# A change to a kernel

A Trainium2 kernel in raw Bass. Each change is traced through the code before it is run; then its result is given, and at the end why.

## The inputs

From the reference program:

~~~python
D_MODEL = 1024
BATCH = 1
SEQ = 512
DEPTH = 1
DEC_BATCH = 1
DEC_SEQ = 64
PAST_LEN = 512
CHUNK = 64
HEAD_DIM = 64
A_HEADS = 8
A_KV_HEADS = 2
A_GROUP = A_HEADS // A_KV_HEADS
WINDOW = 128
WIN_CHUNKS = WINDOW // CHUNK
B_HEADS = 4
D_FF = 2816
ROPE_THETA = 10000.0
RMS_EPS = 1e-6
Q_BLOCK = 128
A_Q_COLS = A_HEADS * HEAD_DIM
A_KV_COLS = A_KV_HEADS * HEAD_DIM
B_QK_COLS = 2 * B_HEADS * HEAD_DIM
B_V_COLS = B_HEADS * 2 * HEAD_DIM
IN_COLS = A_Q_COLS + 2 * A_KV_COLS + 2 * B_QK_COLS + B_V_COLS
MIX_WIDTH = A_Q_COLS + B_V_COLS
SCALE = HEAD_DIM ** -0.5
NEG = -1e30
kernel_name = "hybrid_swa_sink_diff_attn_macaron_step"
~~~

The reference program's inputs, by name, type and shape:

~~~text
x_prompt: float32 [1, 512, 1024]
x_sample: float32 [1, 64, 1024]
cache_a_k: float32 [1, 1, 128, 2, 64]
cache_a_v: float32 [1, 1, 128, 2, 64]
cache_b_k: float32 [1, 1, 512, 8, 64]
cache_b_v: float32 [1, 1, 512, 4, 128]
ffn1_norm: float32 [1, 1024]
ffn1_w_gate: float32 [1, 1024, 2816]
ffn1_w_up: float32 [1, 1024, 2816]
ffn1_w_down: float32 [1, 2816, 1024]
mix_norm: float32 [1, 1024]
w_in: float32 [1, 1024, 2304]
attn_sinks: float32 [1, 8]
lambda_q1: float32 [1, 64]
lambda_k1: float32 [1, 64]
lambda_q2: float32 [1, 64]
lambda_k2: float32 [1, 64]
subln_norm: float32 [1, 128]
w_out: float32 [1, 1024, 1024]
ffn2_norm: float32 [1, 1024]
ffn2_w_gate: float32 [1, 1024, 2816]
ffn2_w_up: float32 [1, 1024, 2816]
ffn2_w_down: float32 [1, 2816, 1024]
final_norm: float32 [1024]
~~~

## The kernel

This version passes the check below. Parts that the changes do not touch are left out, as marked.

~~~python
import concourse.bass as bass
import numpy as np
from concourse import mybir
from contextlib import ExitStack
FP32 = mybir.dt.float32
FP32R = mybir.dt.float32r
ALU = mybir.AluOpType
ACT = mybir.ActivationFunctionType
AX = mybir.AxisListType
P = 128
D_MODEL, D_FF = 1024, 2816
SEQ, DEC = 512, 64
TOK = SEQ + DEC
HALF = TOK // 2
CHUNK, HEAD = 64, 64
PAST, A_PAST = 512, 128
KD = D_MODEL // P
KF = D_FF // P
KF_HALF = KF // 2
PAIRS = 4
B_HEADS = 4
SEQ_TILES = SEQ // P
TOK_TILES = SEQ_TILES + 1
V_COLS = 640
V_HALF = V_COLS // 2
V_K = KD // 2
SLOT = KF_HALF * P
RAW_SLOTS, SPLIT_SLOTS = 4, 2
EPS = 1e-6
NEG = -1e30
SCALE = HEAD ** -0.5
LAM_INIT = 0.2
BANK = 512
TILES = ["ka", "qa0", "qa1", "qa2", "qa3"] + [f"{n}b{h}" for h in range(B_HEADS) for n in "kq"]
V_BLOCKS = 4
FFN_BLOCKS = 2 * KF + 2 * KD
W_V = FFN_BLOCKS
W_TILES = W_V + V_BLOCKS
W_OUT = W_TILES + len(TILES)
W_FFN2 = W_OUT + KD
BLOCKS = W_FFN2 + FFN_BLOCKS
def block_width(w):
    if W_V <= w < W_TILES:
        return V_K * V_HALF
    for first in (0, W_FFN2):
        if first + 2 * KF <= w < first + FFN_BLOCKS:
            return KF_HALF * P
    return KD * P
def make_schedule():
    units, rounds = [], []
    for t in range(PAIRS):
        units += [("A", t, 0), ("A", t, 1), ("As", t, 0)]
    for h in range(B_HEADS):
        units += [("Bs", h, 0)] + [("B", h, i) for i in range(SEQ_TILES)] + [("L", h, 0)]
    events, done = [], [0]
    def fill(n):
        for _ in range(n):
            if done[0] < len(TILES) * KD:
                events.append(("k", done[0] // KD, done[0] % KD))
                done[0] += 1
    def need(n):
        kind, t, _ = units[n]
        last = TILES.index(f"qa{t}" if kind[0] == "A" else f"qb{t}")
        while done[0] < (last + 1) * KD:
            fill(1)
    scored = [n for n, u in enumerate(units) if u[0] != "L"]
    need(0)
    events.append(("S", 0))
    fill(2)
    late = None
    for at, n in enumerate(scored):
        kind = units[n][0]
        if at + 1 < len(scored):
            need(scored[at + 1])
            events.append(("S", scored[at + 1]))
        events.append(("N", n))
        for part in range(2 if kind == "A" else 1):
            r = len(rounds)
            rounds.append((n, part))
            events.append(("T", r))
            if r:
                events.append(("O", r - 1))
            if late is not None and r - late[1] >= 2:
                events.append(("L", late[0]))
                late = None
            fill(2 if kind[0] == "A" else 3)
        if kind == "B" and units[n][2] == SEQ_TILES - 1:
            late = (n + 1, len(rounds) - 1)
    events.append(("O", len(rounds) - 1))
    events.append(("L", late[0]))
    return units, rounds, events
UNITS, ROUNDS, EVENTS = make_schedule()
def hybrid_step(nc, a, o):
    stack = ExitStack()
    with stack:
        def sb(name, shape, dt=FP32, where=stack):
            return where.enter_context(nc.sbuf_tensor(name, shape, dt))
        def sem(name):
            return stack.enter_context(nc.semaphore(name))
        res = sb("res", [P, KD, TOK])
        u_hi = sb("u_hi", [P, KD, TOK], FP32R)
        u_lo = sb("u_lo", [P, KD, TOK], FP32R)
        raw = [sb(f"raw{s}", [P, SLOT]) for s in range(RAW_SLOTS)]
        w_hi = [sb(f"w_hi{s}", [P, SLOT], FP32R) for s in range(SPLIT_SLOTS)]
        w_lo = [sb(f"w_lo{s}", [P, SLOT], FP32R) for s in range(SPLIT_SLOTS)]
        rrow = sb("rrow", [P, TOK])
        sq = sb("sq", [P, TOK])
        ssq = sb("ssq", [P, TOK])
        ones = sb("ones", [P, P])
        eps = sb("eps", [P, 1])
        gains = sb("gains", [P, 4, KD])
# ... lines 112 to 117 left out
            def am(name, shape, dt=FP32):
                return sb(name, shape, dt, att_mem)
# ... lines 120 to 151 left out
        acc = stack.enter_context(nc.psum_tensor("acc", [P, 8, BANK], FP32))
        NORM_BANK = 4
# ... lines 154 to 160 left out
        block_used = sem("block_used")
# ... lines 162 to 167 left out
        res_ready = sem("res_ready")
# ... lines 169 to 181 left out
        x_out = sem("x_out")
# ... lines 183 to 191 left out
        exp_done = sem("exp_done")
# ... lines 193 to 202 left out
        mix_ready = sem("mix_ready")
# ... lines 204 to 208 left out
        def norms_u(phase):
            return KD * phase
        T_BANK, O_BANK = 6, 7
        V_BANK = [4, 5, 6, 7, 0]
        def tile_users(b):
            name = TILES[b]
            return [n for n, u in enumerate(UNITS) if u[0] != "L" and (
                name == "ka" and u[0][0] == "A" or name == f"qa{u[1]}" and u[0][0] == "A"
                or name[1] == "b" and int(name[2]) == u[1] and u[0][0] == "B")]
        score_order = [n for e, n, *_ in EVENTS if e == "S"]
        l_order = [n for e, n, *_ in EVENTS if e == "L"]
        bank_order = [n for e, n, *_ in EVENTS if e in "SL"]
# ... lines 221 to 225 left out
        mix_count = {n: i + 1 for i, n in enumerate(pieces)}
        b_order = [n for n in score_order if UNITS[n][0][0] == "B"]
        copy_count = {n: i + 1 for i, n in enumerate(b_order)}
        def mix_tile(n):
            return UNITS[n][1] + (PAIRS if UNITS[n][0] == "L" else 0)
        def pair(n):
            return 2 + 2 * (order_at[n] % 2)
        def wait_scores_banks(pe, n):
            if order_at[n] < 2:
                return
            former = bank_order[order_at[n] - 2]
            if UNITS[former][0] == "L":
                pe.wait_ge(mix_ready, mix_count[former])
            else:
                pe.wait_ge(exp_done, score_at[former] + 1)
        @block.sync
        def _(sp):
            def load_block(base, i, per, j, src, width, first=False):
                w = base + per * i + j
                slot = (base + j) % RAW_SLOTS
                if not first:
                    sp.wait_ge(split_ready, w - RAW_SLOTS + 1)
                sp.dma_start(raw[slot][:, 0:width], src).then_inc(raw_in[slot], 16)
# ... lines 249 to 254 left out
            def ffn_loads(base, gu, dn, first):
                with sp.Fori(first, KF // 2) as i:
                    for j in range(4):
                        load_block(base, i, 4, j, a[gu][2 * i + j // 2, :, j % 2, :], KD * P)
                with sp.Fori(0, KD // 2) as i:
                    for j in range(4):
                        load_block(base + 2 * KF, i, 4, j, a[dn][2 * i + j // 2, :, j % 2, :], KF_HALF * P)
            ffn_loads(0, "w1gu", "w1d", 1)
            for c in range(V_BLOCKS):
                load_block(W_V + c, 0, 0, 0, a["w_v"][c], V_K * V_HALF)
            sp.wait_ge(block_used, FFN_BLOCKS)
            sp.dma_start(ident[:], a["ident"]).then_inc(consts_in, 16)
            sp.dma_start(trig[:], a["trig"]).then_inc(consts_in, 16)
            sp.dma_start(small[:], a["small"]).then_inc(consts_in, 16)
            for b in range(len(TILES)):
# ... lines 270 to 276 left out
                if b == 3:
# ... lines 278 to 281 left out
                    sp.dma_start(o["ak_s"], k_all_a[:, DEC:A_PAST + DEC]).then_inc(kv_stored, 16)
                    sp.dma_start(o["av_p"], v_new[:, SEQ_TILES - 1, 0:P]).then_inc(kv_stored, 16)
                    sp.dma_start(o["av_s"][0:DEC, :], v_past_a[DEC:A_PAST, :]).then_inc(kv_stored, 16)
                    sp.dma_start(o["av_s"][DEC:A_PAST, :], v_new[0:DEC, SEQ_TILES, 0:P]).then_inc(kv_stored, 16)
                    sp.dma_start(o["bv_p"], v_new[:, 0:SEQ_TILES, P:V_COLS]).then_inc(kv_stored, 16)
                    sp.dma_start(o["bv_s"], v_new[0:DEC, SEQ_TILES, P:V_COLS]).then_inc(kv_stored, 16)
                if b >= 8 and b % 2 == 0:
                    h = (b - 8) // 2
                    sp.wait_ge(rope_done, TILES.index(f"kb{h}") + 1)
                    sp.dma_start(o["bk_p"][h], k_b[:, h % 2, :]).then_inc(k_stored[h], 16)
            for i in range(KD):
                load_block(W_OUT + i, 0, 0, 0, a["w_out"][i], KD * P)
                if i == 2:
                    sp.wait_ge(rope_done, len(TILES))
                    h = B_HEADS - 1
                    sp.dma_start(o["bk_p"][h], k_b[:, h % 2, :]).then_inc(k_stored[h], 16)
# ... lines 298 to 307 left out
        def _(pe):
            def block_ready(w):
                pe.wait_ge(split_ready, w + 1)
            def feature_products(bank, slot, k_in_slot, hi, lo, k, first, last):
                col = k_in_slot * P
                for n, (w_part, x_part) in enumerate(((w_hi, hi), (w_hi, lo), (w_lo, hi))):
                    for t in range(2):
                        m = nc.tensor.matmul(acc[:, bank + t, 0:HALF], w_part[slot][:, col:col + P],
                                             x_part[:, k, t * HALF:(t + 1) * HALF],
                                             start=first and n == 0, stop=last and n == 2)
                return m
            def norm_sums(norm, bank):
                pe.wait_ge(ssq_added, KD * (norm + 1))
                for t in range(2):
                    m = nc.tensor.matmul(acc[:, bank + t, 0:HALF], ones[:], ssq[:, t * HALF:(t + 1) * HALF],
                                         start=True, stop=True)
                m.then_inc(sum_done, 1)
            def gate_up(base, i, ffn, peeled):
                for j in range(2):
                    for part in range(2):
                        q = 2 * j + part
                        block_ready(base + 4 * i + q)
                        bank = 2 * q
                        if not peeled or i > 0:
                            pe.wait_ge((g_out, u_out)[part], KF * ffn + 2 * i + j - 1)
                        elif j == 1 and part == 0:
                            pe.wait_ge(rms_done, NORMS_BEFORE[ffn] + 1)
                        for k in range(KD):
                            if peeled and q == 0:
                                pe.wait_ge(u_ready, norms_u(2 * ffn) + k + 1)
                            m = feature_products(bank, (base + q) % SPLIT_SLOTS, k, u_hi, u_lo, k,
                                                 k == 0, k == KD - 1)
                        m.then_inc(block_used, 1)
                        if peeled and q == 0:
                            norm_sums(2 * ffn, NORM_BANK)
            def ffn(base, ffn_no):
                gate_up(base, 0, ffn_no, True)
                with pe.Fori(1, KF // 2) as i:
                    gate_up(base, i, ffn_no, False)
                down = base + 2 * KF
                def down_pair(i, peeled):
                    for j in range(2):
                        if not peeled:
                            pe.wait_ge(res_ready, DOWNS_BEFORE[ffn_no] + 2 * i + j - 1)
                        for c in range(2):
                            q = 2 * j + c
                            block_ready(down + 4 * i + q)
                            for kk in range(KF_HALF):
                                k = c * KF_HALF + kk
                                if peeled and j == 0:
                                    pe.wait_ge(h_ready, KF * ffn_no + k + 1)
                                m = feature_products(2 * j, (down + q) % SPLIT_SLOTS, kk, h_hi, h_lo, k,
                                                     k == 0, k == KF - 1)
                            m.then_inc(block_used, 1)
                pe.wait_ge(u_out, KF * ffn_no + KF - 1)
                down_pair(0, True)
                with pe.Fori(1, KD // 2) as i:
                    down_pair(i, False)
            pe.wait_ge(set_up, 2)
            ffn(0, 0)
            for c in range(2):
                for kc in range(2):
                    w = W_V + 2 * c + kc
                    block_ready(w)
                    for tt in range(TOK_TILES):
                        n_tok = P if tt < SEQ_TILES else DEC
                        if kc == 0:
                            if c == 1:
                                pe.wait_ge(v_out, tt + 1)
                            elif tt == TOK_TILES - 1:
                                pe.wait_ge(res_ready, KD - 1)
                        for k in range(V_K):
                            kg = V_K * kc + k
# ... lines 381 to 388 left out
                        if kc == 1 and tt < TOK_TILES - 1:
                            m.then_inc(v_done, 1)
                    m.then_inc(block_used, 1)
                    if c == 0 and kc == 0:
                        norm_sums(1, 2)
# ... lines 394 to 398 left out
            def scores(n):
                kind, t, i = UNITS[n]
                bank = pair(n)
                names = ("ka", f"qa{t}") if kind[0] == "A" else (f"kb{t}", f"qb{t}")
                pe.wait_ge(rope_done, max(TILES.index(x) for x in names) + 1)
                wait_scores_banks(pe, n)
                if n == 0:
# ... lines 406 to 454 left out
            def values(r):
                n, part = ROUNDS[r]
                kind, t, i = UNITS[n]
                pe.wait_ge(probs_t_ready, r + 1)
                pt = probs_t[:, r % 2, :]
                if part == 0 and r:
                    former = ROUNDS[r - 1][0]
                    if UNITS[former][0][0] == "A":
                        pe.wait_ge(mix_ready, mix_count[former])
                    else:
                        pe.wait_ge(o_copied, copy_count[former])
                if kind == "A":
                    rows = slice(HEAD * part, HEAD * part + HEAD)
                    for qi in range(2):
                        tile = 2 * i + qi
                        for s in range(1 if tile == 0 else 0, 2):
                            m = nc.tensor.matmul(acc[rows, O_BANK, qi * P:(qi + 1) * P],
                                                 v_new[:, tile - 1 + s, HEAD * part:HEAD * part + HEAD],
                                                 pt[:, (2 * qi + s) * P:(2 * qi + s + 1) * P],
                                                 start=s == (tile == 0), stop=s == 1)
                elif kind == "As":
                    for e in range(2):
                        rows = slice(HEAD * e, HEAD * e + HEAD)
                        nc.tensor.matmul(acc[rows, O_BANK, 0:DEC], v_past_a[:, rows], pt[:, e * DEC:(e + 1) * DEC],
                                         start=True, stop=False)
                        m = nc.tensor.matmul(acc[rows, O_BANK, 0:DEC], v_new[0:DEC, SEQ_TILES, rows],
                                             pt[0:DEC, P + e * DEC:P + (e + 1) * DEC], start=False, stop=True)
                elif kind == "B":
                    for j in range(i + 1):
                        m = nc.tensor.matmul(acc[:, O_BANK, 0:P], pt[:, j * P:(j + 1) * P],
                                             v_new[:, j, P * (t + 1):P * (t + 2)], start=j == 0, stop=j == i)
                else:
                    for j in range(SEQ_TILES):
                        nc.tensor.matmul(acc[0:DEC, O_BANK, 0:P], pt[:, j * DEC:(j + 1) * DEC],
                                         v_past_b[:, j, P * t:P * (t + 1)], start=j == 0, stop=False)
                    m = nc.tensor.matmul(acc[0:DEC, O_BANK, 0:P], pt[0:DEC, SEQ_TILES * DEC:TOK_TILES * DEC],
                                         v_new[0:DEC, SEQ_TILES, P * (t + 1):P * (t + 2)], start=False, stop=True)
                m.then_inc(o_done, 1)
            def heads_back(n):
                h = UNITS[n][1]
                wait_scores_banks(pe, n)
                pe.wait_ge(ob_ready, h + 1)
                bank = pair(n)
                for tt in range(SEQ_TILES):
                    nc.tensor.transpose(acc[:, bank, tt * P:(tt + 1) * P], o_b[:, h % 2, tt, :], ident[:])
                nc.tensor.transpose(acc[:, bank + 1, 0:DEC], o_b[0:DEC, h % 2, SEQ_TILES, :],
                                    ident[0:DEC, 0:DEC]).then_inc(ob_turned, 1)
            for event in EVENTS:
                if event[0] == "k":
                    _, b, k = event
                    if k == 0:
                        block_ready(W_TILES + b)
                        if b == 0:
                            pe.wait_ge(v_out, 2 * TOK_TILES)
                            pe.wait_ge(rms_done, 3)
                        else:
                            pe.wait_ge(x_out, b)
                    m = feature_products(0, (W_TILES + b) % SPLIT_SLOTS, k, u_hi, u_lo, k, k == 0, k == KD - 1)
                    if k == KD - 1:
                        m.then_inc(block_used, 1)
                elif event[0] == "S":
                    scores(event[1])
                elif event[0] == "T":
                    transposes(event[1])
                elif event[0] == "O":
                    values(event[1])
                elif event[0] == "L":
                    heads_back(event[1])
            for d in range(KD):
                block_ready(W_OUT + d)
                bank = 2 * (d % 2)
                if d >= 2:
                    pe.wait_ge(res_ready, KD + d - 1)
                elif d == 0:
                    pe.wait_ge(x_out, len(TILES))
                else:
                    pe.wait_ge(exp_done, len(score_order))
                    pe.wait_ge(mix_ready, mix_count[bank_order[-1]])
                for k in range(KD):
                    if d == 0:
                        pe.wait_ge(mix_ready, max(c for n, c in mix_count.items() if mix_tile(n) == k))
                    m = feature_products(bank, (W_OUT + d) % SPLIT_SLOTS, k, mix_hi, mix_lo, k, k == 0, k == KD - 1)
                m.then_inc(block_used, 1)
            pe.wait_ge(res_ready, 2 * KD)
            ffn(W_FFN2, 1)
            norm_sums(3, NORM_BANK)
        @block.scalar
        def _(act):
            def hi_part(w, width, w_static):
                act.wait_ge(raw_in[w_static % RAW_SLOTS], 16 * arrivals(w, w_static))
                if w_static >= SPLIT_SLOTS:
                    act.wait_ge(block_used, w - SPLIT_SLOTS + 1)
                nc.scalar.activation(w_hi[w_static % SPLIT_SLOTS][:, 0:width],
                                     raw[w_static % RAW_SLOTS][:, 0:width], ACT.Copy).then_inc(hi_ready, 1)
            def arrivals(w, w_static):
                if isinstance(w, int):
                    return w // RAW_SLOTS + 1
                return w_static // RAW_SLOTS + 1 + w.iteration
            class Later:
                def __init__(self, first, i):
                    self.first, self.iteration = first, i
                def __sub__(self, n):
                    return self.first - n + 4 * self.iteration
            def square(d):
                act.wait_ge(ssq_added, square.before + d)
                nc.scalar.activation(sq[:], res[:, d, :], ACT.Square).then_inc(sq_ready, 1)
            def rms(count, bank):
                act.wait_ge(sum_done, count + 1)
                nc.scalar.activation(rrow[:, :].rearrange("p (t n) -> p t n", t=2), acc[:, bank:bank + 2, 0:HALF],
                                     ACT.Sqrt, scale=1.0 / D_MODEL, bias=eps[:, 0:1]).then_inc(rms_done, 1)
            def u_hi_part(norm, d):
                nc.scalar.activation(u_hi[:, d, :], res[:, d, :], ACT.Copy,
                                     scale=gains[:, norm, d:d + 1]).then_inc(uhi_ready, 1)
            def static_wait():
                act.wait_ge(gains_in, 16)
# ... lines 570 to 597 left out
            def residual_next(norm, d, count):
                act.wait_ge(res_ready, count + d + 1)
                act.wait_ge(ssq_added, KD * norm + d)
                static_wait()
                if norm < 3:
                    nc.scalar.activation(u_hi[:, d, :], res[:, d, :], ACT.Copy,
                                         scale=gains[:, norm, bass.ds(d, 1)]).then_inc(uhi_ready, 1)
                nc.scalar.activation(sq[:], res[:, d, :], ACT.Square).then_inc(sq_ready, 1)
            def ffn(base, ffn_no):
                gate_up(base, 0, ffn_no)
                with act.Fori(1, KF // 2 - 1) as i:
                    gate_up(base, i, ffn_no)
                gate_up(base, KF // 2 - 1, ffn_no)
                down = base + 2 * KF
                def down_pair(i):
                    for j in range(2):
                        for c in range(2):
                            w_static = down + 2 * j + c + 2
                            w = Later(w_static, i) if not isinstance(i, int) else w_static + 4 * i
                            if not isinstance(w, int) or w < BLOCKS:
                                hi_part(w, block_width(w) if isinstance(w, int) else SLOT, w_static)
                        residual_next(2 * ffn_no + 1, 2 * i + j, DOWNS_BEFORE[ffn_no])
                with act.Fori(0, KD // 2 - 1) as i:
                    down_pair(i)
                down_pair(KD // 2 - 1)
            ffn(0, 0)
            for c in range(2):
                for kc in range(2):
# ... lines 626 to 635 left out
                    if kc == 1:
                        for tt in range(TOK_TILES):
# ... lines 638 to 640 left out
                            else:
                                act.wait_ge(block_used, w + 1)
                            act.wait_ge(r_ready, 2)
                            nc.scalar.activation(v_new[0:n_tok, tt, c * V_HALF:(c + 1) * V_HALF],
# ... lines 645 to 648 left out
            def exps(n):
# ... lines 650 to 653 left out
                if sl >= 2:
                    act.wait_ge(turned_done, last_round[score_order[sl - 2]] + 1)
                bank = pair(n)
                pr = probs[:, par, :]
# ... lines 658 to 673 left out
                else:
                    m = nc.scalar.activation(pr[:, 0:TOK].rearrange("p (c n) -> p c n", c=2),
                                             acc[:, bank:bank + 2, 0:HALF], ACT.Exp,
                                             scale=SCALE, bias=st[:, par, 1, 0:1], accum_out=st[:, par, 4, 0:1])
                m.then_inc(exp_done, 1)
            def copy_turned(r):
                n, part = ROUNDS[r]
                kind, t, i = UNITS[n]
                act.wait_ge(turned_done, r + 1)
                if r >= 2:
                    act.wait_ge(o_done, r - 1)
                pt = probs_t[:, r % 2, :]
                if kind == "As":
                    nc.scalar.activation(pt[:, 0:P], acc[:, T_BANK, 0:P], ACT.Copy)
                    m = nc.scalar.activation(pt[0:DEC, P:2 * P], acc[0:DEC, T_BANK, P:2 * P], ACT.Copy)
                elif kind == "Bs":
                    nc.scalar.activation(pt[:, 0:4 * DEC], acc[:, T_BANK, 0:4 * DEC], ACT.Copy)
                    m = nc.scalar.activation(pt[0:DEC, 4 * DEC:5 * DEC], acc[0:DEC, T_BANK, 4 * DEC:5 * DEC], ACT.Copy)
                else:
                    cols = slice(P if kind == "A" and i == 0 else 0, BANK if kind == "A" else (i + 1) * P)
                    m = nc.scalar.activation(pt[:, cols], acc[:, T_BANK, cols], ACT.Copy)
                m.then_inc(probs_t_ready, 1)
            def outputs(r):
                n, part = ROUNDS[r]
                kind, t, i = UNITS[n]
                if kind == "A" and part == 0:
                    return
                act.wait_ge(o_done, r + 1)
                if kind[0] == "A":
                    to = slice(256 * i, 256 * (i + 1)) if kind == "A" else slice(SEQ, TOK)
                    nc.scalar.activation(mix_hi[:, t, to], acc[:, O_BANK, 0:to.stop - to.start],
                                         ACT.Copy).then_inc(mixhi_ready, 1)
                else:
                    tt = SEQ_TILES if kind == "Bs" else i
                    n_tok = DEC if kind == "Bs" else P
                    if t >= 2:
                        act.wait_ge(ob_turned, t - 1)
                    nc.scalar.activation(o_b[0:n_tok, t % 2, tt, :], acc[0:n_tok, O_BANK, 0:P],
                                         ACT.Copy).then_inc(o_copied, 1)
                    m = None
            def root(n):
                h = UNITS[n][1]
                act.wait_ge(ss_ready, TOK_TILES * (h + 1))
                nc.scalar.activation(ss_o[:, 1, h % 2, 0:TOK_TILES], ss_o[:, 0, h % 2, 0:TOK_TILES], ACT.Sqrt,
                                     scale=1.0 / P, bias=eps[:, 0:1]).then_inc(ss_root, 1)
            def mix_hi_b(n):
                h = UNITS[n][1]
                act.wait_ge(ob_turned, h + 1)
                act.wait_ge(coef_ready, 1)
                bank = pair(n)
                nc.scalar.activation(mix_hi[:, PAIRS + h, 0:SEQ], acc[:, bank, :], ACT.Copy, scale=lam[:, 6:7])
                nc.scalar.activation(mix_hi[:, PAIRS + h, SEQ:TOK], acc[:, bank + 1, 0:DEC], ACT.Copy,
                                     scale=lam[:, 6:7]).then_inc(mixhi_ready, 1)
            for event in EVENTS:
                if event[0] == "k" and event[2] == KD - 1:
                    w = W_TILES + event[1]
                    hi_part(w + 2, block_width(w + 2), w + 2)
                elif event[0] == "S":
                    exps(event[1])
                elif event[0] == "T":
                    copy_turned(event[1])
                elif event[0] == "O":
                    outputs(event[1])
                elif event[0] == "L":
                    root(event[1])
                    mix_hi_b(event[1])
            for d in range(KD):
                w = W_OUT + d
                hi_part(w + 2, block_width(w + 2), w + 2)
                residual_next(2, d, KD)
            ffn(W_FFN2, 1)
            rms(NORMS_BEFORE[1] + 1, NORM_BANK)
        @block.vector
        def _(dve):
            chain = [0]
            def then(ins):
                chain[0] += 1
                ins.then_inc(dv, 1)
                dve.wait_ge(dv, chain[0])
            def lo_part(w, width, w_static):
                dve.wait_ge(hi_ready, w + 1)
                nc.vector.tensor_tensor(w_lo[w_static % SPLIT_SLOTS][:, 0:width], raw[w_static % RAW_SLOTS][:, 0:width],
                                        w_hi[w_static % SPLIT_SLOTS][:, 0:width].bitcast(FP32),
                                        ALU.subtract).then_inc(split_ready, 1)
            def u_lo_part(norm, d):
                nc.vector.scalar_tensor_tensor(out=u_lo[:, d, :], in0=res[:, d, :], scalar=gains[:, norm, bass.ds(d, 1)],
                                               in1=u_hi[:, d, :].bitcast(FP32), op0=ALU.mult,
                                               op1=ALU.subtract).then_inc(u_ready, 1)
# ... lines 762 to 769 left out
            def halves(t):
                return t.rearrange("p (t n) -> p t n", t=2)
            def gate_up(base, i, ffn_no):
                for j in range(2):
                    f = 2 * i + j
                    for part in range(2):
# ... lines 776 to 778 left out
                        bank = 2 * q
                        dve.wait_ge(block_used, w - 1)
                        if part == 0:
                            if isinstance(i, int) and i == 0 and j == 0:
# ... lines 783 to 797 left out
            def next_u(norm, d):
                dve.wait_ge(uhi_ready, norms_u(norm) + d + 1)
                u_lo_part(norm, d)
            def ffn(base, ffn_no):
                gate_up(base, 0, ffn_no)
                with dve.Fori(1, KF // 2 - 1) as i:
                    gate_up(base, i, ffn_no)
                gate_up(base, KF // 2 - 1, ffn_no)
                down = base + 2 * KF
                def down_pair(i):
                    for j in range(2):
                        d = 2 * i + j
                        for c in range(2):
                            w = down + 4 * i + 2 * j + c + 2
                            if not isinstance(w, int) or w < BLOCKS:
                                lo_part(w, block_width(w) if isinstance(w, int) else SLOT, down + 2 * j + c + 2)
                        dve.wait_ge(block_used, down + 4 * i + 2 * j + 2)
                        nc.vector.scalar_tensor_tensor(out=halves(res[:, d, :]), in0=acc[:, 2 * j:2 * j + 2, 0:HALF],
                                                       scalar=0.5, in1=halves(res[:, d, :]), op0=ALU.mult,
                                                       op1=ALU.add).then_inc(res_ready, 1)
                        if ffn_no == 0:
                            next_u(1, d)
                with dve.Fori(0, KD // 2 - 1) as i:
                    down_pair(i)
                down_pair(KD // 2 - 1)
            ffn(0, 0)
            for c in range(2):
                for kc in range(2):
                    w = W_V + 2 * c + kc
                    lo_part(w + 2, block_width(w + 2), w + 2)
                    if c == 0 and kc == 0:
                        dve.wait_ge(rms_done, 3)
                        nc.vector.reciprocal(r_tok[:, 1, 0:SEQ_TILES], r_tok[:, 0, 0:SEQ_TILES])
                        nc.vector.reciprocal(r_tok[0:DEC, 1, SEQ_TILES:TOK_TILES],
                                             r_tok[0:DEC, 0, SEQ_TILES:TOK_TILES]).then_inc(r_ready, 1)
                        nc.vector.reciprocal(rrow[:], rrow[:]).then_inc(r_ready, 1)
                        dve.wait_ge(consts_in, 48)
# ... lines 835 to 849 left out
            def take_projection(b):
                dve.wait_ge(block_used, W_TILES + b + 1)
                if b == 0:
                    dve.wait_ge(trig_ready, 2)
                else:
                    dve.wait_ge(rope_done, b)
                nc.vector.stream_shuffle(halves(turned[:, :]), acc[:, 0:2, 0:HALF],
                                         [(i + 16) % 32 for i in range(32)]).then_inc(turn_done, 1)
                nc.vector.tensor_tensor(halves(rope_x[:, :]), acc[:, 0:2, 0:HALF], halves(trig_r[:, 0, :]),
                                        ALU.mult).then_inc(x_out, 1)
            def maxima(n):
                kind, t, i = UNITS[n]
# ... lines 862 to 889 left out
                else:
                    cols = slice(0, 2 if kind == "B" else 1)
                    nc.vector.tensor_scalar(s[:, 1, cols], s[:, 0, cols], -SCALE, None, ALU.mult).then_inc(max_ready, 1)
            def normalise(n):
                kind, t, i = UNITS[n]
                sl = score_at[n]
                par = sl % 2
                s = st[:, par]
                pr = probs[:, par, :]
                dve.wait_ge(exp_done, sl + 1)
                cols = slice(0, {"A": 4, "As": 1, "B": 2, "Bs": 1}[kind])
                if kind[0] == "A":
                    then(nc.vector.tensor_tensor(s[:, 4, cols], s[:, 4, cols], s[:, 3, cols], ALU.add))
                then(nc.vector.reciprocal(s[:, 5, cols], s[:, 4, cols]))
                if kind == "A":
                    for q in range(4):
                        m = nc.vector.tensor_scalar(pr[:, 256 * q:256 * (q + 1)], pr[:, 256 * q:256 * (q + 1)],
                                                    s[:, 5, q:q + 1], None, ALU.mult)
                elif kind == "As":
                    m = nc.vector.tensor_scalar(pr[:, 0:A_PAST + DEC], pr[:, 0:A_PAST + DEC], s[:, 5, 0:1], None, ALU.mult)
                elif kind == "B":
                    nc.vector.tensor_tensor(s[:, 6, 0:1], s[:, 5, 1:2], lam[:, 4:5], ALU.mult)
                    w = (i + 1) * P
                    then(nc.vector.tensor_scalar(pr[:, 0:w], pr[:, 0:w], s[:, 5, 0:1], None, ALU.mult))
                    m = nc.vector.scalar_tensor_tensor(out=pr[:, 0:w], in0=pr[:, BANK:BANK + w], scalar=s[:, 6, 0:1],
                                                       in1=pr[:, 0:w], op0=ALU.mult, op1=ALU.add)
                else:
                    then(nc.vector.tensor_tensor(s[:, 6, 0:1], s[:, 5, 0:1], lam[:, 5:6], ALU.mult))
                    if t:
                        dve.wait_ge(turned_done, last_round[units_bs[t - 1]] + 1)
                    m = nc.vector.tensor_scalar(diag[:], ident2[:], s[:, 6, 0:1], None, ALU.mult)
                m.then_inc(probs_ready, 1)
            def outputs(r):
                n, part = ROUNDS[r]
                kind, t, i = UNITS[n]
                if kind == "A" and part == 0:
                    return
                if kind[0] == "A":
                    dve.wait_ge(mixhi_ready, mix_count[n])
                    to = slice(256 * i, 256 * (i + 1)) if kind == "A" else slice(SEQ, TOK)
                    m = nc.vector.tensor_tensor(mix_lo[:, t, to], acc[:, O_BANK, 0:to.stop - to.start],
                                                mix_hi[:, t, to].bitcast(FP32), ALU.subtract)
                    m.then_inc(mix_ready, 1)
                else:
                    tt = SEQ_TILES if kind == "Bs" else i
                    n_tok = DEC if kind == "Bs" else P
                    dve.wait_ge(o_copied, copy_count[n])
                    if copy_count[n] > 1:
                        dve.wait_ge(ss_ready, copy_count[n] - 1)
                    nc.vector.tensor_tensor_reduce(out=sq_o[0:n_tok, :], in0=o_b[0:n_tok, t % 2, tt, :],
                                                   in1=o_b[0:n_tok, t % 2, tt, :], scale=1.0, scalar=0.0,
                                                   op0=ALU.mult, op1=ALU.add,
                                                   accum_out=ss_o[0:n_tok, 0, t % 2, tt:tt + 1]).then_inc(ss_ready, 1)
            def heads_back(n):
                h = UNITS[n][1]
                dve.wait_ge(ss_root, h + 1)
                then(nc.vector.reciprocal(ss_o[:, 2, h % 2, 0:TOK_TILES], ss_o[:, 1, h % 2, 0:TOK_TILES]))
                for tt in range(TOK_TILES):
                    m = nc.vector.tensor_scalar(o_b[:, h % 2, tt, :], o_b[:, h % 2, tt, :],
                                                ss_o[:, 2, h % 2, tt:tt + 1], None, ALU.mult)
                m.then_inc(ob_ready, 1)
                bank = pair(n)
                dve.wait_ge(mixhi_ready, mix_count[n])
                nc.vector.scalar_tensor_tensor(out=mix_lo[:, PAIRS + h, 0:SEQ], in0=acc[:, bank, :], scalar=lam[:, 6:7],
                                               in1=mix_hi[:, PAIRS + h, 0:SEQ].bitcast(FP32), op0=ALU.mult,
                                               op1=ALU.subtract)
                nc.vector.scalar_tensor_tensor(out=mix_lo[:, PAIRS + h, SEQ:TOK], in0=acc[:, bank + 1, 0:DEC],
                                               scalar=lam[:, 6:7], in1=mix_hi[:, PAIRS + h, SEQ:TOK].bitcast(FP32),
                                               op0=ALU.mult, op1=ALU.subtract).then_inc(mix_ready, 1)
            for event in EVENTS:
                if event[0] == "k" and event[2] == KD - 1:
                    take_projection(event[1])
                    w = W_TILES + event[1]
                    lo_part(w + 2, block_width(w + 2), w + 2)
                elif event[0] == "S":
                    maxima(event[1])
                elif event[0] == "N":
                    normalise(event[1])
                elif event[0] == "O":
                    outputs(event[1])
                elif event[0] == "L":
                    heads_back(event[1])
            for d in range(KD):
                w = W_OUT + d
                lo_part(w + 2, block_width(w + 2), w + 2)
                dve.wait_ge(block_used, w + 1)
                bank = 2 * (d % 2)
                nc.vector.tensor_tensor(halves(res[:, d, :]), acc[:, bank:bank + 2, 0:HALF], halves(res[:, d, :]),
                                        ALU.add).then_inc(res_ready, 1)
                next_u(2, d)
            dve.wait_ge(kv_stored, KV_STORES)
            for h in range(B_HEADS):
                dve.wait_ge(k_stored[h], 16)
            ffn(W_FFN2, 1)
            dve.wait_ge(rms_done, NORMS_BEFORE[1] + 2)
            nc.vector.reciprocal(rrow[:], rrow[:]).then_inc(r_ready, 1)
            dve.wait_ge(r_ready, NORMS_BEFORE[1] + 2)
            for d in range(KD):
                nc.vector.scalar_tensor_tensor(out=res[:, d, :], in0=res[:, d, :], scalar=gains[:, 3, d:d + 1],
                                               in1=rrow[:], op0=ALU.mult, op1=ALU.mult).then_inc(y_ready, 1)
        @block.gpsimd
        def _(gp):
            steps = [0]
            def then(ins):
                steps[0] += 1
                ins.then_inc(gp_step, 1)
                gp.wait_ge(gp_step, steps[0])
            def sums(norm, times, loop=False):
                if norm:
                    gp.wait_ge(sum_done, SUMS_BEFORE[norm])
                nc.gpsimd.memset(ssq[:], 0.0).then_inc(ssq_zero, 1)
                gp.wait_ge(ssq_zero, norm + 1)
                with gp.Fori(0, KD) as d:
                    gp.wait_ge(sq_ready, KD * norm + d + 1)
                    gp.wait_ge(ssq_added, KD * norm + d)
                    nc.gpsimd.tensor_tensor(ssq[:], ssq[:], sq[:], ALU.add).then_inc(ssq_added, 1)
            sums(0, KD)
            sums(1, KD)
            gp.wait_ge(block_used, FFN_BLOCKS)
            nc.gpsimd.memset(q_diag[:], 0.0).then_inc(zeroed, 1)
            gp.wait_ge(r_ready, 3)
# ... lines 1011 to 1015 left out
            for b, name in enumerate(TILES):
                gp.wait_ge(turn_done, b + 1)
                then(nc.gpsimd.tensor_tensor(turned[:], turned[:], trig_r[:, 1, :], ALU.mult))
                gp.wait_ge(x_out, b + 1)
                if name == "ka":
                    nc.gpsimd.tensor_tensor(k_a[:], rope_x[:, 0:SEQ], turned[:, 0:SEQ], ALU.add)
                    m = nc.gpsimd.tensor_tensor(k_all_a[:, A_PAST:A_PAST + DEC], rope_x[:, SEQ:TOK],
                                                turned[:, SEQ:TOK], ALU.add)
                else:
# ... lines 1025 to 1027 left out
                    if former:
                        gp.wait_ge(scores_done, max(score_at[n] for n in former) + 1)
                    if name[0] == "k":
                        if int(name[2]) >= 2:
# ... lines 1032 to 1035 left out
                    else:
# ... lines 1037 to 1040 left out
                        if before:
                            gp.wait_ge(scores_done, max(score_at[n] for n in before) + 1)
                        for e in range(2):
                            rows = slice(HEAD * e, HEAD * e + HEAD)
# ... lines 1045 to 1052 left out
KV_STORES = 16 * 8
NORMS_BEFORE = (0, 3)
SUMS_BEFORE = (0, 1, 3, 4)
DOWNS_BEFORE = (0, 2 * KD)
last_round = {u: r for r, (u, _) in enumerate(ROUNDS)}
units_bs = [n for n, u in enumerate(UNITS) if u[0] == "Bs"]
HEAD_ORDER = np.concatenate([np.arange(0, 16), np.arange(32, 48), np.arange(16, 32), np.arange(48, 64)])
def kernel(**inputs):
# ... lines 1061 to 1064 left out
    def tiled(w, cols):
        k, n = w.shape
        return w.reshape(k // P, P, n // cols, cols).transpose(2, 1, 0, 3).reshape(n // cols, P, -1)
    def gate_up(g, u):
        return np.stack([tiled(g, P), tiled(u, P)], axis=2)
    def down(w):
        t = tiled(w, P).reshape(KD, P, 2, -1)
        return t
    def per_partition(v):
        return v.reshape(-1, P).T
# ... lines 1075 to 1078 left out
    wqa, wka, wva, wqb, wkb, wvb = np.split(w_in, cuts, axis=1)
    def head_cols(w, heads):
        return np.concatenate([w[:, h * HEAD + HEAD_ORDER] for h in heads], axis=1)
    groups = [head_cols(wka, (0, 1))] + [head_cols(wqa, (t, t + PAIRS)) for t in range(PAIRS)]
# ... lines 1083 to 1089 left out
    w_out = tiled(x["w_out"][0][rows], P)
    def keys(c, heads):
        c = c[:, :, HEAD_ORDER]
        return c.transpose(1, 2, 0).reshape(heads // 2, P, -1)
# ... lines 1094 to 1096 left out
    dims = np.tile(HEAD_ORDER, 2)
# ... lines 1098 to 1101 left out
    sink_s = np.concatenate([np.tile(sinks[0:4], (HEAD, 1)), np.tile(sinks[4:8], (HEAD, 1))], axis=0)
    lam = np.concatenate([x[n][0] for n in ("lambda_q1", "lambda_k1", "lambda_q2", "lambda_k2")])[None]
    small = np.concatenate([np.tile(sink_p, (P, 1)), sink_s, x["subln_norm"][0][:, None], np.tile(lam, (P, 1))], axis=1)
# ... lines 1105 to 1123 left out
    a = {k: nc.dram_tensor(f"in_{k}", v.shape, mybir.dt.from_np(v.dtype), kind="ExternalInput").ap()
         for k, v in arrays.items()}
    o = {k: nc.dram_tensor(f"out_{k}", s, FP32, kind="ExternalOutput").ap() for k, s in outs.items()}
# ... lines 1127 to 1129 left out
    back = np.argsort(HEAD_ORDER)
    def keys_back(k, heads):
        return k.reshape(heads, HEAD, -1)[:, back].transpose(2, 0, 1)
    y = g["y"].transpose(1, 0, 2).reshape(D_MODEL, TOK).T
# ... lines 1134 to 1142 left out
~~~

## The check

Each version is built for the chip and then run in the instruction-level simulator with its race detector on. The run must end, and the outputs must be finite and agree with the reference within bounds. A version can fail by a data race, a semaphore race, a deadlock, NaN or inf, wrong values, a read of memory that it has not written, or a refusal by the build. The simulator fills memory that was never written with NaN and refuses most reads of bytes that still belong to an earlier tile.

## Change 1, to the kernel above

~~~diff
--- before.py
+++ after.py
@@ -33,6 +33,7 @@
 BANK = 512
 TILES = ["ka", "qa0", "qa1", "qa2", "qa3"] + [f"{n}b{h}" for h in range(B_HEADS) for n in "kq"]
 V_BLOCKS = 4
+FILL_START, FILL_A, FILL_B = 3, 2, (3, 3, 3, 2)
 FFN_BLOCKS = 2 * KF + 2 * KD
 W_V = FFN_BLOCKS
 W_TILES = W_V + V_BLOCKS
@@ -53,41 +54,48 @@
     for h in range(B_HEADS):
         units += [("Bs", h, 0)] + [("B", h, i) for i in range(SEQ_TILES)] + [("L", h, 0)]
     events, done = [], [0]
+    steps = (len(TILES) + 1) * KD - 1
     def fill(n):
         for _ in range(n):
-            if done[0] < len(TILES) * KD:
+            if done[0] < steps:
                 events.append(("k", done[0] // KD, done[0] % KD))
                 done[0] += 1
-    def need(n):
+    def score(n):
         kind, t, _ = units[n]
         last = TILES.index(f"qa{t}" if kind[0] == "A" else f"qb{t}")
         while done[0] < (last + 1) * KD:
             fill(1)
+        events.append(("S", n))
     scored = [n for n, u in enumerate(units) if u[0] != "L"]
-    need(0)
-    events.append(("S", 0))
-    fill(2)
-    late = None
+    score(0)
+    fill(FILL_START)
+    score(1)
+    fill(FILL_START)
+    events.append(("N", 0))
+    waiting = []
     for at, n in enumerate(scored):
-        kind = units[n][0]
-        if at + 1 < len(scored):
-            need(scored[at + 1])
-            events.append(("S", scored[at + 1]))
-        events.append(("N", n))
-        for part in range(2 if kind == "A" else 1):
+        kind, head, i = units[n]
+        parts = 2 if kind == "A" else 1
+        for part in range(parts):
             r = len(rounds)
             rounds.append((n, part))
             events.append(("T", r))
-            if r:
-                events.append(("O", r - 1))
-            if late is not None and r - late[1] >= 2:
-                events.append(("L", late[0]))
-                late = None
-            fill(2 if kind[0] == "A" else 3)
-        if kind == "B" and units[n][2] == SEQ_TILES - 1:
-            late = (n + 1, len(rounds) - 1)
-    events.append(("O", len(rounds) - 1))
-    events.append(("L", late[0]))
+            if part == parts - 1:
+                if at + 1 < len(scored):
+                    events.append(("N", scored[at + 1]))
+                if at + 2 < len(scored):
+                    score(scored[at + 2])
+            fill(FILL_A if kind[0] == "A" else FILL_B[head])
+            events.append(("O", r))
+            waiting = [(e, m, k - 1) for e, m, k in waiting]
+            while waiting and waiting[0][2] == 0:
+                e, m, _ = waiting.pop(0)
+                events.append((e, m))
+        if kind == "B" and i == SEQ_TILES - 1:
+            waiting += [("R", n + 1, 1), ("L", n + 1, 2)]
+    fill(steps)
+    events += [(e, m) for e, m, _ in waiting]
+    events.append(("k", len(TILES), KD - 1))
     return units, rounds, events
 UNITS, ROUNDS, EVENTS = make_schedule()
 def hybrid_step(nc, a, o):
@@ -330,6 +338,8 @@
                         bank = 2 * q
                         if not peeled or i > 0:
                             pe.wait_ge((g_out, u_out)[part], KF * ffn + 2 * i + j - 1)
+                        elif ffn and j == 0:
+                            pe.wait_ge(res_ready, 2 * KD - 1 + part)
                         elif j == 1 and part == 0:
                             pe.wait_ge(rms_done, NORMS_BEFORE[ffn] + 1)
                         for k in range(KD):
@@ -499,9 +509,28 @@
                     nc.tensor.transpose(acc[:, bank, tt * P:(tt + 1) * P], o_b[:, h % 2, tt, :], ident[:])
                 nc.tensor.transpose(acc[:, bank + 1, 0:DEC], o_b[0:DEC, h % 2, SEQ_TILES, :],
                                     ident[0:DEC, 0:DEC]).then_inc(ob_turned, 1)
+            def out_step(d, k):
+                bank = 2 * (d % 2)
+                if k == 0:
+                    block_ready(W_OUT + d)
+                    if d >= 2:
+                        pe.wait_ge(res_ready, KD + d - 1)
+                    elif d == 0:
+                        pe.wait_ge(x_out, len(TILES))
+                    else:
+                        pe.wait_ge(exp_done, len(score_order))
+                        pe.wait_ge(mix_ready, mix_count[bank_order[-1]])
+                if d == 0:
+                    pe.wait_ge(mix_ready, max(c for n, c in mix_count.items() if mix_tile(n) == k))
+                m = feature_products(bank, (W_OUT + d) % SPLIT_SLOTS, k, mix_hi, mix_lo, k, k == 0, k == KD - 1)
+                if k == KD - 1:
+                    m.then_inc(block_used, 1)
             for event in EVENTS:
                 if event[0] == "k":
                     _, b, k = event
+                    if b == len(TILES):
+                        out_step(0, k)
+                        continue
                     if k == 0:
                         block_ready(W_TILES + b)
                         if b == 0:
@@ -520,22 +549,9 @@
                     values(event[1])
                 elif event[0] == "L":
                     heads_back(event[1])
-            for d in range(KD):
-                block_ready(W_OUT + d)
-                bank = 2 * (d % 2)
-                if d >= 2:
-                    pe.wait_ge(res_ready, KD + d - 1)
-                elif d == 0:
-                    pe.wait_ge(x_out, len(TILES))
-                else:
-                    pe.wait_ge(exp_done, len(score_order))
-                    pe.wait_ge(mix_ready, mix_count[bank_order[-1]])
+            for d in range(1, KD):
                 for k in range(KD):
-                    if d == 0:
-                        pe.wait_ge(mix_ready, max(c for n, c in mix_count.items() if mix_tile(n) == k))
-                    m = feature_products(bank, (W_OUT + d) % SPLIT_SLOTS, k, mix_hi, mix_lo, k, k == 0, k == KD - 1)
-                m.then_inc(block_used, 1)
-            pe.wait_ge(res_ready, 2 * KD)
+                    out_step(d, k)
             ffn(W_FFN2, 1)
             norm_sums(3, NORM_BANK)
         @block.scalar
@@ -725,7 +741,7 @@
                 nc.scalar.activation(mix_hi[:, PAIRS + h, SEQ:TOK], acc[:, bank + 1, 0:DEC], ACT.Copy,
                                      scale=lam[:, 6:7]).then_inc(mixhi_ready, 1)
             for event in EVENTS:
-                if event[0] == "k" and event[2] == KD - 1:
+                if event[0] == "k" and event[2] == KD - 1 and event[1] < len(TILES):
                     w = W_TILES + event[1]
                     hi_part(w + 2, block_width(w + 2), w + 2)
                 elif event[0] == "S":
@@ -734,8 +750,9 @@
                     copy_turned(event[1])
                 elif event[0] == "O":
                     outputs(event[1])
+                elif event[0] == "R":
+                    root(event[1])
                 elif event[0] == "L":
-                    root(event[1])
                     mix_hi_b(event[1])
             for d in range(KD):
                 w = W_OUT + d
@@ -940,7 +957,7 @@
                                                    in1=o_b[0:n_tok, t % 2, tt, :], scale=1.0, scalar=0.0,
                                                    op0=ALU.mult, op1=ALU.add,
                                                    accum_out=ss_o[0:n_tok, 0, t % 2, tt:tt + 1]).then_inc(ss_ready, 1)
-            def heads_back(n):
+            def head_norm(n):
                 h = UNITS[n][1]
                 dve.wait_ge(ss_root, h + 1)
                 then(nc.vector.reciprocal(ss_o[:, 2, h % 2, 0:TOK_TILES], ss_o[:, 1, h % 2, 0:TOK_TILES]))
@@ -948,6 +965,8 @@
                     m = nc.vector.tensor_scalar(o_b[:, h % 2, tt, :], o_b[:, h % 2, tt, :],
                                                 ss_o[:, 2, h % 2, tt:tt + 1], None, ALU.mult)
                 m.then_inc(ob_ready, 1)
+            def heads_back(n):
+                h = UNITS[n][1]
                 bank = pair(n)
                 dve.wait_ge(mixhi_ready, mix_count[n])
                 nc.vector.scalar_tensor_tensor(out=mix_lo[:, PAIRS + h, 0:SEQ], in0=acc[:, bank, :], scalar=lam[:, 6:7],
@@ -957,7 +976,7 @@
                                                scalar=lam[:, 6:7], in1=mix_hi[:, PAIRS + h, SEQ:TOK].bitcast(FP32),
                                                op0=ALU.mult, op1=ALU.subtract).then_inc(mix_ready, 1)
             for event in EVENTS:
-                if event[0] == "k" and event[2] == KD - 1:
+                if event[0] == "k" and event[2] == KD - 1 and event[1] < len(TILES):
                     take_projection(event[1])
                     w = W_TILES + event[1]
                     lo_part(w + 2, block_width(w + 2), w + 2)
@@ -967,6 +986,8 @@
                     normalise(event[1])
                 elif event[0] == "O":
                     outputs(event[1])
+                elif event[0] == "R":
+                    head_norm(event[1])
                 elif event[0] == "L":
                     heads_back(event[1])
             for d in range(KD):
~~~

### Trace

1. The hunks in order.
 - Constants: `FILL_START, FILL_A, FILL_B = 3, 2, (3, 3, 3, 2)`.
 - `make_schedule`: the step limit becomes `(len(TILES) + 1) * KD - 1`. Scores run two units ahead, `O` comes in its own round, and `R` and `L` are queued in `waiting`. One last `k` event is added.
 - PE `gate_up`: a wait on `res_ready` for `ffn and j == 0`; banks 0 and 2.
 - PE `out_step(d, k)`: banks 0-3, `mix_hi`/`mix_lo`, and the semaphores `split_ready`, `res_ready`, `mix_ready`, `x_out`, `exp_done`, `block_used`. `k` events with `b == 13` call it.
 - PE tail: the loop starts at d = 1, and `wait_ge(res_ready, 2 * KD)` is gone.
 - ACT: `k` events are filtered by `event[1] < len(TILES)`, and `root` moves to `R`.
 - DVE: `heads_back` is split into `head_norm` (`R`) and `heads_back` (`L`), with the same filter.

2. Probability slots when scoring two ahead. The new order is T(n), N(n+1), S(n+2). `exps(n+2)` has `act.wait_ge(turned_done, last_round[score_order[sl - 2]] + 1)`, so slot `sl % 2` is rewritten only after the transposes of unit n, which stand earlier in the list. DVE `normalise(n)` also precedes S(n+2). The hidden parts of `exps`, `maxima`, `scores` and `transposes` are not judged. The printed guard closes the slot question.

3. Score banks. `bank_order` takes only `S` and `L`, so `R` takes no pair. L(0) comes after S(B1,1) and S(B1,2); its former entry is S(B1,1), and the wait is `exp_done` for it. The ACT event for that lies earlier. S(B1,3) follows on S(B1,2), and S(Bs2) follows on L(0) through `mix_ready`. Each of these waits points backwards in the event list. They close at `wait_scores_banks`.

4. `O_BANK` and `probs_t`. PE now does O(r) before T(r+1). `values(r)` waits for `probs_t_ready >= r + 1`, from ACT T(r), which is earlier. For a new unit it waits for `mix_ready` or `o_copied` of the former one, from O(r-1). `copy_turned(r)` waits for `o_done >= r - 1`, given by values(r-2). All of these point backwards.

5. `R` and `L` contents. `root` waits for `ss_ready >= 5(h+1)`; R(h) follows O of Bs(h+1), so DVE has already given those five. `head_norm` waits for `ss_root` and gives `ob_ready`. PE `heads_back` waits for `ob_ready`, ACT `mix_hi_b` for `ob_turned`, and DVE `heads_back` for `mixhi_ready`. The chain for one head therefore runs PE L, ACT L, DVE L, and ends in `mix_ready`.

6. The counter `done[0]` by hand through the A part. `score(0)` needs qa0, index 1, so 16 steps. Two fills of 3 give 22. The A part has 4 pairs of 2 + 2 + 1 rounds, 20 rounds, each with fill 2: 62. Do the needs force more? S(A1,0) needs 24 and stands at 28; S(A2,0) needs 32 and stands at 38; S(A3,0) needs 40 and stands at 48; S(Bs0) needs 56 and stands at 58. None is forced.

7. The B part.
 - Head 0: Bs 65, B0 68, B1 71. At B2, S(Bs1) needs 72, so one is forced: 72, then 75. B3 78.
 - Head 1: 81, 84, 87. At B2 S(Bs2) forces 88, then 91. B3 94.
 - Head 2: 97, 100, 103. At B2 S(Bs3) forces 104, then fill 3 gives 107. B3 gives 110.
 - Head 3: the Bs3 round has fill 2. The limit is 14 * 8 - 1 = 111, so one step is added, number 110.

 Steps 104 to 110 are `("k", 13, 0)` to `("k", 13, 6)`, that is, `out_step(0, 0..6)`.

8. Are the inputs of these output steps finished? `out_step(0, k)` has `pe.wait_ge(mix_ready, max(c for n, c in mix_count.items() if mix_tile(n) == k))`. `mix_tile` gives t for A units and 4 + h for `L`.
 - k = 0, 1, 2 in the round of B(2,2): pairs 0-2, whose O events are long past.
 - k = 3 in the round of B(2,3): pair 3, past.
 - k = 4 and 5 in the same round: L(0) and L(1). L(1) is emitted in the round of B(2,0), since `waiting` got count 2 after B(1,3), and Bs2 and B(2,0) lower it to 0. Past.
 - k = 6 in the round of Bs3: L(2). After the round of B(2,3), `waiting += [("R", n + 1, 1), ("L", n + 1, 2)]`. The round of Bs3 lowers these to 0 and 1, emitting R(2) only, and that comes after `fill` and O. L(2) is emitted at the end of the round of B(3,0).

 So `("k", 13, 6)` stands ahead of R(2) and L(2) in the list.

9. Can something else satisfy that wait? `mix_ready` is raised in DVE `outputs` for the A kinds (once per A or As unit, 12 in all) and in DVE `heads_back`, once per head. Before L(2) the total is 12 + 2 = 14. The line building `pieces` is left out, but `mix_count` numbers the pieces from 1 and `heads_back` uses `mix_count[n]` against `mixhi_ready`, raised in that same order. L(2) is the fifteenth, so the wait is for 15. DVE reaches 15 only after `mixhi_ready` from ACT `mix_hi_b(2)`, which waits for `ob_turned >= 3`, and that comes from PE `heads_back` of head 2. PE is blocked at `out_step(0, 6)` in front of that instruction. A blocked wait on an engine's own stream keeps later events of that stream from issuing, so the cycle is PE on DVE on ACT on PE. No timing resolves it.

10. Is the arithmetic of step 7 sensitive to where `fill` stands? The `score(scored[at + 2])` call precedes `fill` in the last part, as used. `FILL_B[head]` reads the head of the unit of the round, so the 2 applies only to head 3, and heads 0-2 use 3. Even the smaller fill adds step 110 in the Bs3 round. The finding stands.

11. The remaining places. Does `out_step(0, 0)` find its weights? ACT and DVE split block `w + 2` at `("k", 11, 7)`, which is W_OUT, and the `x_out >= 13` wait protects banks 0 and 1. Does the second FFN overwrite banks early? Bank 0 waits for `res_ready >= 15`, the add for d = 6; bank 2 waits for 16, d = 7. These match banks 0 and 2 of `2 * (d % 2)`. The removed wait is replaced.

12. Weighing. The slot, bank and FFN changes close on printed waits. The output projection taken into the filler runs one round-pair too far: PE needs the mixed tile of head 2 before its own transposes for head 2. This is certain on every schedule, and nothing found comes earlier. The forecast is a hang while the last head is under way. What remains open is only the unseen construction of `pieces`.

Verdict before the run: it deadlocks (chance of passing: 4 in 100).

### Result

The version deadlocked.

~~~text
DeadlockException: Deadlock detected!
simulate(): machine quiescent with 17 timeline(s) still parked — deadlock:
  Core 0: PE waits for DVE, DVE waits for ACT, ACT waits for PE.
  The program has branches, so an instruction said to be still to come may never run.
  Core 0: PE is stuck at I-2828 (Matmult, kernel.py:323): mix_ready (Sem153) is 14 and must be >= 15. DVE I-6148 (TensorScalarPtr, kernel.py:975) would add 1, but comes 20 instructions after I-6120, where DVE is stuck; 1 more instruction would add to it.
  Core 0: DVE is stuck at I-6120 (EventSemaphore, just before kernel.py:956): o_copied (Sem147) is 15 and must be >= 16. ACT I-4944 (Activation, kernel.py:727) would add 1, but comes 1 instruction after I-4943, where ACT is stuck; 4 more instructions would add to it.
  Core 0: ACT is stuck at I-4943 (EventSemaphore, just before kernel.py:727): o_done (Sem146) is 35 
~~~

## Trying a fix

Steps 8 and 9 found this. PE's `mix_ready`, 14 against 15, is `("k", 13, 6)` emitted before `L(2)`. The DVE line, `o_copied` 15 against 16, is downstream; ACT's `o_done` 35 line is cut. `fill` must hold output steps until their heads' `L` events exist.

~~~diff
--- before.py
+++ after.py
@@ -58,5 +58,6 @@
     def fill(n):
         for _ in range(n):
-            if done[0] < steps:
+            turned = sum(e[0] == "L" for e in events)
+            if done[0] < steps and done[0] - len(TILES) * KD - PAIRS < turned:
                 events.append(("k", done[0] // KD, done[0] % KD))
                 done[0] += 1
~~~

The second test holds only numbers from 108 on. Numbers 108 and 109 find `L(0)` and `L(1)` listed; 110 needs three `L` events, so it moves to the round of B(3,1), after `L(2)`. Projection fills are untouched, and the closing `fill(steps)` still precedes the last step. Banks 0 and 1 stay separate from the score pairs. The left-out waits and any race that the hang hid are the remaining risk, judged moderate to small. Chance of passing: 87 in 100.

The patched version passed the check.

The run confirms that the order of events was the fault and that no second fault lay behind it in the simulator; the patched version was not run on a chip. The patch cures the fault. It gives up one thing: output step 110 no longer fills the Bs3 round and moves to that of B(3,1). Setting the last entry of `FILL_B` to 0 would be another place, leaving that step to the closing `fill(steps)`; it was not run.

## Why change 1 failed

A wait on an in-order stream can pass only if nothing that its count depends on, directly or through the waits of other engines, stands behind it on that stream. Here PE's own `heads_back` for the head must come before the output step that reads that head's mixed tile. Before the change, the loop over `d` followed all of `EVENTS`, so the same `mix_ready` wait always came after the work it needed.

The waits are in the program itself, so a chip would hang too (not run). The code decides this; the Trainium skill's page "Debugging Trainium Hangs" lists an unsatisfiable set of waits as a cause.

The trace in hindsight. The forecast was right. Steps 7 to 9 decided it, and the counts 110, 14 and 15 recount correctly. Step 5 is false for the last head: "R(h) follows O of Bs(h+1)". There is no Bs4; R(3) comes from `events += [(e, m) for e, m, _ in waiting]`. Step 12's "one round-pair too far" is loose but fits: the first `fill` after L(2) is in the round of B(3,1), two rounds after Bs3, and the patched version puts k = 6 there. Step 9 gives a real cycle through `ob_turned`, but the message shows an earlier one, through `o_done` and `o_copied`, because O(35) also stands behind the blocked step. Step 9 leaned on the left-out `pieces`; the printed 14 against 15 settles that numbering. Step 2 left hidden helpers unjudged, so step 12's "What remains open is only the unseen construction of `pieces`" is false: those helpers were open too.

To carry over. When filler work on an in-order stream starts consuming results that the same event list makes later, count the filler's position at each round and check that nothing its waits depend on, directly or through the waits of other engines, stands behind it on its own stream. A producer event listed ahead of the filler is enough if its own waits, and those of every event ahead of it, all point backwards too.
